# A change to a kernel

A Trainium2 kernel in raw Bass. Each change is traced through the code before it is run; then its result is given, and at the end why.

## The inputs

From the reference program:

~~~python
D_MODEL = 1024
BATCH = 1
SEQ = 256
DEPTH = 2
N_A = DEPTH // 2
N_B = DEPTH - N_A
N_DENSE = (DEPTH + 1) // 2
N_MOE = DEPTH // 2
GLA_HEADS = 4
GLA_DK = D_MODEL // 2 // GLA_HEADS
GLA_DV = D_MODEL // GLA_HEADS
GLA_QK = GLA_HEADS * GLA_DK
GLA_V = GLA_HEADS * GLA_DV
GLA_GATE_RANK = 16
GLA_GATE_NORM = 16.0
GLA_CHUNK = 64
GLA_IN = 2 * GLA_QK + GLA_V + GLA_GATE_RANK + GLA_V
SB_HEADS = 8
SB_HEAD_DIM = D_MODEL // SB_HEADS
SB_BLOCK = 128
FFN_DIM = 2816
N_EXPERTS = 8
TOP_K = 2
EXPERT_DIM = 3584
RMS_EPS = 1e-6
HEAD_DIM = 64
A_HEADS = 16
A_WIDTH = A_HEADS * HEAD_DIM
DILATED_PAIRS = ((128, 1), (512, 4), (2048, 16))
B_HEADS = D_MODEL // (2 * HEAD_DIM)
B_QK_WIDTH = 2 * B_HEADS * HEAD_DIM
B_V_DIM = 2 * HEAD_DIM
B_WIDTH = B_HEADS * B_V_DIM
IN_WIDTHS = (A_WIDTH, A_WIDTH, A_WIDTH, A_WIDTH,
             B_QK_WIDTH, B_QK_WIDTH, B_WIDTH, B_WIDTH,
             D_MODEL, D_MODEL)
IN_TOTAL = sum(IN_WIDTHS)
ROPE_THETA = 500000.0
ROPE_DIM = HEAD_DIM // 4
def setup_inputs(seed=0):
    out = dict(first_inputs(seed))
    for name, value in second_inputs(seed + 1).items():
        if name != "x":
            out[name + "_2"] = value
    return out
def setup_inputs(seed=0):
    import zlib
    import numpy as np
    out = dict(_drawn_inputs(seed))
    spreads = {}
    factors = {'norm_w_2': 3.996, 'lambda_k1_2': 3.127, 'subln_w_2': 8.0}
    for name, (base, spread) in spreads.items():
        noise = np.random.default_rng([zlib.crc32(name.encode()), seed]).standard_normal(out[name].shape)
        drawn = base * np.exp(spread * noise) if base else spread * noise
        out[name] = jnp.asarray(drawn.astype(out[name].dtype))
    for name, factor in factors.items():
        out[name] = (out[name] * factor).astype(out[name].dtype)
    return out
~~~

## The kernel

This version passes the check below. Parts that the changes do not touch are left out, as marked.

~~~python
import math
from contextlib import ExitStack, nullcontext
import concourse.bass as bass
from concourse import mybir
F32 = mybir.dt.float32
F32R = mybir.dt.float32r
I32 = mybir.dt.int32
ALU = mybir.AluOpType
ACT = mybir.ActivationFunctionType
AX = mybir.AxisListType.X
P = 128
D = 1024
S = 256
TT = S // P
KC = D // P
EPS = 1e-6
SUB_EPS = 1e-5
GLA_H, GLA_DK, GLA_DV, GLA_C, GLA_RANK = 4, 128, 256, 64, 16
# ... lines 19 to 25 left out
FC = 256
# ... lines 27 to 29 left out
A_H, A_HD = 16, 64
B_H, B_HD = 8, 64
NEG = -1e30
# ... lines 33 to 35 left out
FIRST, SECOND = slice(0, SLOT // 2), slice(SLOT // 2, SLOT)
RING, RING_WIDE = 2, 4
MOE_RING = 7
G_ATTN0, G_FFN0, G_KV, G_ATTN1, G_FFN1, G_HY0, G_HY1 = (KC * i for i in range(7))
G_BGATE = 7 * KC
G_HEAD = G_BGATE + GLA_H
G_SUB = G_HEAD + 2
# ... lines 43 to 49 stand in the diff
    _n += _w
N_CONST = _n
def room(ctx, nc, name, shape, dt=F32):
    tensor = ctx.enter_context(nc.sbuf_tensor(name, shape, dt))
    rest = -(-(-math.prod(shape[1:]) // 8) * 32) % LINE
    if rest:
        ctx.enter_context(nc.sbuf_tensor(name + "_rest", [P, rest // 4], F32))
    return tensor
class Sem:
    def __init__(self, nc, ctx, name):
        self.sem = ctx.enter_context(nc.semaphore(name))
# ... lines 61 to 63 left out
    def close(self, n):
        self.base += n
class Sems:
# ... lines 67 to 77 left out
    def close(self, **counts):
        for name, n in counts.items():
            self.of[name].close(n)
class Stream:
# ... lines 82 to 90 left out
        self.last = {}
# ... lines 92 to 110 left out
        self.last[name] = n
# ... lines 112 to 131 left out
    def round_tile(self, act, place, memory, landed, value, before, first_half=None):
# ... lines 133 to 136 left out
        if before is not None:
            act.wait_ge(self.used, before)
        self.nc.scalar.activation(self.high[:, place, FIRST], memory[:, FIRST], ACT.Copy).then_inc(self.rounded_first, 1)
        if first_half is not None:
            act.wait_ge(landed, value)
        self.nc.scalar.activation(self.high[:, place, SECOND], memory[:, SECOND], ACT.Copy).then_inc(self.rounded, 1)
    def rest_of_tile(self, dve, place, memory, rounded):
        dve.wait_ge(self.rounded_first, rounded)
        self.nc.vector.tensor_tensor(self.low[:, place, FIRST], memory[:, FIRST], self.high[:, place, FIRST].bitcast(F32),
                                     ALU.subtract).then_inc(self.split_first, 1)
# ... lines 147 to 167 left out
def build(nc, I, out, stop=None, cap=CAP):
    with ExitStack() as ctx:
        K = Core()
        K.nc, K.I, K.ctx, K.cap = nc, I, ctx, cap
        K.block = ctx.enter_context(nc.Block())
        def sb(name, shape, dt=F32):
            return room(ctx, nc, name, shape, dt)
        K.h = sb("h", [P, TT, D])
        K.xT = (sb("xT_high", [P, KC, S], F32R), sb("xT_low", [P, KC, S], F32R))
        K.xn = sb("xn", [P, TT, D])
        K.ring = sb("ring", [P, RING, SLOT])
        high, low = sb("w_high", [P, SPLIT, SLOT], F32R), sb("w_low", [P, SPLIT, SLOT], F32R)
        K.consts = sb("consts_sb", [P, N_CONST])
        K.gains = sb("gains_sb", [P, N_GAINS])
        K.stat, K.sums, K.sums2 = sb("stat", [P, 4, TT]), sb("sums", [P, 2, TT]), sb("sums_again", [P, 2, TT])
        K.rstd, K.rstd1 = sb("rstd", [P, TT]), sb("rstd_first", [P, TT])
        K.bank = [ctx.enter_context(nc.psum_tensor(f"bank{i}", [P, 512], F32)) for i in range(8)]
        K.W = Stream(nc, ctx, "w_", high, low)
        K.s_x00, K.s_x01, K.s_half, K.s_x1, K.s_ident, K.s_consts, K.s_out = (ctx.enter_context(nc.semaphore(n)) for n in ("x_loaded_00", "x_loaded_01", "first_half_landed", "x_loaded_1", "ident_loaded", "consts_loaded", "out_stored"))
        K.mm, K.evac_act, K.evac_dve = (Sem(nc, ctx, n) for n in ("matmul", "evac_act", "evac_dve"))
        K.norm = {n: Sem(nc, ctx, n) for n in ("sumsq", "var", "std", "rstd", "xT_psum", "xT_high", "xT_low", "rowed", "sumsq2", "chain_norm", "std2",
                                               "h_scaled", "scaled_first", "scaled")}
        K.norm["chain"] = K.norm["chain_norm"]
        K.wr = tuple(sb("route_w_" + n, [P, KC, N_EXPERTS], F32R) for n in ("high", "low"))
        K.s_wr_high, K.s_wr_low = (ctx.enter_context(nc.semaphore("route_w_" + n)) for n in ("rounded", "rest"))
        K.gains_twice = sb("gains_twice", [P, KC])
        K.s_twice = ctx.enter_context(nc.semaphore("gains_twice"))
        K.w_router = sb("w_router", [P, KC, N_EXPERTS])
        K.s_router = ctx.enter_context(nc.semaphore("moe_router_loaded"))
        K.s_rows = ctx.enter_context(nc.semaphore("rows_loaded"))
        K.s_rowed = ctx.enter_context(nc.semaphore("rows_times_norm"))
        K.row_of_norm, K.row_last = sb("row_of_norm", [P, D]), sb("row_last", [P, D])
        K.lam_in = sb("lam_in", [P, 2, 4, B_HD])
        K.sems = {}
# ... lines 202 to 206 left out
        K.hy = K.sems
        K.const = lambda name: K.consts[:, C_AT[name][0]:C_AT[name][0] + C_AT[name][1]]
        K.ident = K.const("ident")
        K.slots = [(i, K.ring[:, i, :]) for i in range(RING)]
        before_hybrid = ctx.enter_context(ExitStack())
        wide = room(before_hybrid, nc, "ring_wide", [P, RING_WIDE - RING, SLOT], F32)
        K.slots_wide = K.slots + [(RING + i, wide[:, i, :]) for i in range(RING_WIDE - RING)]
# ... lines 214 to 281 left out
def plan_proj(K, name, n, slots, head=False, given=0):
    at = list(range(K.W.taken, K.W.taken + given))
# ... lines 284 to 293 left out
    K.t_gla = plan_proj(K, "gla_in_tiles", 6, wide, True)
    K.t_gla_out = plan_proj(K, "gla_out_tiles", 2, wide, True)
    K.t_ffn = {u: K.W.plan(wide, tile_parts(I["ffn_tiles"][i])) for i, u in enumerate(step_order(FFN_STEPS))}
    K.t_sb = [K.W.plan(wide, tile_parts(I["sb_in_tiles"][2 * SB_BLOCKS[j][0] + half])) for j, half in tile_order(6, True)]
    K.t_sb_out = plan_proj(K, "sb_out_tiles", 2, wide, True)
def wait_all(eng, waits):
    for sem, n in waits:
# ... lines 301 to 304 left out
class Turn:
    def __init__(self, K, targets, banks, ready):
        self.K, self.targets, self.banks, self.ready, self.nt = K, targets, banks, ready, len(targets)
# ... lines 308 to 312 left out
    def wait(self, eng, name, n):
        eng.wait_ge(self.K.norm[name].sem, self.base[name] + n)
# ... lines 315 to 321 left out
        K = self.K
# ... lines 323 to 330 left out
    def act(self, act, n):
        K = self.K
        for j, (_, dst) in enumerate(self.targets):
            for t in range(TT):
# ... lines 335 to 338 left out
                for c in range(4):
                    last = K.nc.scalar.activation(self.piece(dst[0], n, t, c), K.bank[self.banks[n][t]][:, c * P:(c + 1) * P], ACT.Copy,
                                                  scale=self.gain(j, n, c))
                last.then_inc(K.norm["xT_high"].sem, 1)
    def dve(self, dve, n):
        K = self.K
# ... lines 345 to 353 left out
        K = self.K
# ... lines 355 to 366 left out
        self.K.nc.vector.scalar_tensor_tensor(out=self.K.stat[:, 0, :], in0=self.K.sums[:, 0, :], scalar=EPS * D, in1=self.K.sums[:, 1, :],
                                              op0=ALU.add, op1=ALU.add).then_inc(self.K.norm["var"].sem, 1)
# ... lines 369 to 382 left out
        K = self.K
# ... lines 384 to 391 left out
        K = self.K
# ... lines 393 to 397 left out
        K = self.K
        self.wait(dve, "rowed", 2)
        K.nc.vector.tensor_scalar(K.h[:, 1, 0:512], K.h[:, 1, 0:512], K.rstd[:, 1:2], None, ALU.mult).then_inc(K.norm["scaled"].sem, 1)
        K.nc.vector.scalar_tensor_tensor(out=K.h[:, 1, 512:D], in0=K.h[:, 1, 512:D], scalar=K.rstd[:, 1:2], in1=self.row[:, 512:D],
                                         op0=ALU.mult, op1=ALU.mult).then_inc(K.norm["scaled"].sem, 1)
# ... lines 403 to 411 left out
        K = self.K
# ... lines 413 to 418 left out
        K = self.K
# ... lines 420 to 424 left out
        K, n = self.K, 0
# ... lines 426 to 428 left out
            ins.then_inc(K.norm["chain"].sem, 1)
# ... lines 430 to 436 left out
        K.nc.vector.tensor_scalar(K.stat[:, 2, :], K.stat[:, 2, :], 1.0 / D, EPS, ALU.mult, ALU.add).then_inc(K.norm["chain"].sem, 1)
# ... lines 438 to 441 left out
        K = self.K
        self.wait(dve, "std2", 1)
        K.nc.vector.reciprocal(K.stat[:, 3, :], K.stat[:, 3, :]).then_inc(K.norm["chain"].sem, 1)
# ... lines 445 to 459 left out
        K = self.K
# ... lines 461 to 467 left out
def project(K, blocks, lhs, dst=None, head=None, tail=None, lhs_ready=(), target=lambda j: 0):
# ... lines 469 to 473 left out
    add = dst is None
# ... lines 475 to 557 left out
        last = matmul3(nc, bank[:], tuple(x[:, kk, t * P:(t + 1) * P] for x in lhs), W.operand(place, slice(k * 512, (k + 1) * 512)),
                       start=(kk == 0), stop=(kk == KC - 1))
    return last
def transposes(nc, K, bank, srcs, width=P):
    for j, src in enumerate(srcs):
        last = nc.tensor.transpose(bank[:, j * width:(j + 1) * width], src, K.ident)
    return last
def gla(K, head):
    nc, W, B = K.nc, K.W, K.bank
    first, first_out = K.t_gla[0], K.t_gla_out[0]
# ... lines 568 to 570 left out
    with ExitStack() as ctx:
        def sb(name, shape):
            return room(ctx, nc, name, shape, F32)
        def sem(name):
            return K.ctx.enter_context(nc.semaphore(name))
# ... lines 576 to 586 left out
        rows = sb("gla_rstd_rows", [GLA_RANK, S])
# ... lines 588 to 599 left out
        flat = lambda x: x[:].rearrange("p h s -> p (h s)")
# ... lines 601 to 612 left out
        YT_BANK = {(0, 0): 0, (0, 1): 1, (1, 0): 5, (1, 1): 4}
# ... lines 614 to 620 left out
        with nullcontext(K.block) as block:
# ... lines 622 to 629 left out
            def _(pe):
# ... lines 631 to 668 left out
                def score(g):
# ... lines 670 to 689 left out
                def values(g, t):
                    pe.wait_ge(ev["state"], ev.at("state", states(g, 1 + t)))
                    for hd in heads(g):
                        o = pair(B[O_BANK[g, t]])[:, hd % 2, :]
                        last = nc.tensor.matmul(o, aT[:, hd, t, :], v(t, hd), start=True, stop=True, skip_group_check=True)
                        for half in range(2):
                            n = 2 * t + half
                            if n:
                                last = nc.tensor.matmul(o[half * GLA_C:(half + 1) * GLA_C, :], qd[:, hd, n * GLA_C:(n + 1) * GLA_C], state[:, n - 1, hd, :],
                                                        start=False, stop=True, skip_group_check=True)
                    last.then_inc(ev["values"], 1)
# ... lines 701 to 764 left out
            def _(act):
# ... lines 766 to 779 left out
                def squares(g, t):
                    act.wait_ge(ev["values"], ev.at("values", out_index(g, t)))
                    for hd in heads(g):
                        nc.scalar.activation(K.xn[:, t, hd * GLA_DV:(hd + 1) * GLA_DV], pair(B[O_BANK[g, t]])[:, hd % 2, :], ACT.Square,
                                             accum_out=stat_at(0, g, t, hd % 2)).then_inc(ev["squared"], 1)
# ... lines 785 to 989 left out
        ev.close(exp=2, z=1, ln=1, silu=2, values=4, oT_high=4, head_var=2, head_std=2, squared=8, score=2, qk_turned=4, yb=8, out=3,
                 chain=4, chain_b=2, turned=2, pT=2, masked=2, values_out=6, sigmoid=1, merged=4)
    return tail
def ffn(K, head):
    nc, W, B = K.nc, K.W, K.bank
# ... lines 995 to 1129 left out
    f.close(gu=N, silu=2 * N, hid=2 * N, tp=N, high=N, hT=N, down=3, added=4)
    return tail
def stick_breaking(K, head):
    nc, B, W = K.nc, K.bank, K.W
    W3 = 3 * P
    first, first_out = K.t_sb[0], K.t_sb_out[0]
# ... lines 1136 to 1142 left out
        oT = xq
# ... lines 1144 to 1158 left out
        flat = lambda x, i: x[:, i % 2, :, :].rearrange("p h w -> p (h w)")
# ... lines 1160 to 1204 left out
                        nc.tensor.matmul(z[:, S:W3], kT[:, h, P:S], qT[:, h, P:S], start=True, stop=True).then_inc(e["score"], 1)
# ... lines 1206 to 1219 left out
                def values(i):
                    pe.wait_ge(e["weights"], e.at("weights", i + 1))
                    projected(pe, 4 + i // 2)
                    if i < 2:
                        pe.wait_ge(e["k_out"], e.at("k_out", 4))
                        pe.wait_ge(e["q_out"], e.at("q_out", 4))
                    for g in range(2):
                        h, b, x = 2 * i + g, B[VALUES_BANK[i]][:, g * S:(g + 1) * S], mw[:, i % 2, g, :]
                        v = U[:, :, 2 * D + h * P:2 * D + (h + 1) * P]
                        nc.tensor.matmul(b, v[:, 0, :], x[:, 0:S], start=True, stop=True, skip_group_check=True)
                        last = nc.tensor.matmul(b[:, P:S], v[:, 1, :], x[:, S:W3], start=False, stop=True, skip_group_check=True)
                    last.then_inc(e["values"], 1)
# ... lines 1232 to 1301 left out
                def log(i):
                    act.wait_ge(e["expn"], e.at("expn", i + 1))
                    nc.scalar.activation(flat(la, i), flat(la, i), ACT.Ln, bias=1.0).then_inc(e["ln"], 1)
# ... lines 1305 to 1480 left out
class ExpertSems:
    def __init__(self, nc, ctx, prefix, stream, first, value, scattered_before):
        (self.sel, self.gath, self.xh, self.xg, self.silu, self.hid, self.tp, self.hh, self.hT, self.ya, self.yv, self.gps,
         self.gst, self.sc, self.add, self.half) = (
            ctx.enter_context(nc.semaphore(prefix + n)) for n in
# ... lines 1486 to 1491 left out
def moe(K, head):
# ... lines 1493 to 1499 left out
    with ExitStack() as ctx:
# ... lines 1501 to 1524 left out
        rows = (sb("rows_high", [P, TT, D], F32R), sb("rows_low", [P, TT, D], F32R))
# ... lines 1526 to 1532 left out
        def make_sel(dve, G, pair, slot_numbers):
            for q in range(2):
                for t in range(TT):
                    ins = nc.vector.tensor_scalar(sel[:, t, q * P:(q + 1) * P], slot_numbers, posm[:, t, bass.ds(pair * 2 + q, 1)], None, ALU.is_equal)
# ... lines 1537 to 1655 left out
        def act_run(act, G, n, last_tile, late):
# ... lines 1657 to 1661 left out
            def turned(s):
# ... lines 1663 to 1694 left out
        def dve_run(dve, G, n, last_tile, first_step, third_step, late):
# ... lines 1696 to 1698 left out
            def turned(s):
# ... lines 1700 to 1806 left out
def moe_overflow(K, tail, overflows, table, order, number, slots, run0, make_sel, gather, gathered_act, gathered_dve, scatter, scattered,
# ... lines 1808 to 1828 left out
    with nullcontext(K.block) as block:
# ... lines 1830 to 1860 left out
        def _(act):
# ... lines 1862 to 1868 left out
            def after():
# ... lines 1870 to 1872 left out
                for t in range(TT):
                    act.wait_ge(again_landed, 16 * SPLIT + t + 1)
                    for c in range(4):
                        last = nc.scalar.activation(tail.piece(K.xT[0], 0, t, c), K.bank[tail.banks[0][t]][:, c * P:(c + 1) * P], ACT.Copy,
                                                    scale=tail.gain(0, 0, c))
# ... lines 1878 to 1902 left out
def route(K, posm, gate, table, rows, head, choose):
    nc, B, E = K.nc, K.bank, N_EXPERTS
    with ExitStack() as ctx:
# ... lines 1906 to 1920 left out
        with nullcontext(K.block) as block:
# ... lines 1922 to 1959 left out
            def _(dve):
# ... lines 1961 to 1979 left out
                before = K.const("before").rearrange("p (e f) -> p e f", e=E).unsqueeze(1).broadcast_to([P, TT, E, E])
# ... lines 1981 to 2013 left out
QA, KA, VA, ZA, QB, KB, VB, ZB, GA, GB = range(10)
# ... lines 2015 to 2022 left out
class Beside:
# ... lines 2024 to 2039 left out
    def act(self, act, v):
        K, j = self.K, v // 2
        if v % 2:
            act.wait_ge(K.mm.sem, K.mm.at(j + 1))
            K.nc.scalar.activation(self.dst(j, 0), self.banks[0][:], ACT.Copy,
                                   scale=1.0 if j in self.unscaled else K.rstd[:, 0:1]).then_inc(K.evac_act.sem, 1)
# ... lines 2046 to 2056 left out
    def close(self):
        for sem in (self.K.mm, self.K.evac_act, self.K.evac_dve):
            sem.close(self.n)
# ... lines 2060 to 2069 left out
def hybrid(K, layer, head):
# ... lines 2071 to 2075 left out
    W3 = 3 * P
# ... lines 2077 to 2090 left out
    with ExitStack() as ctx:
# ... lines 2092 to 2095 left out
        lam = sb("lam", [P, 8], ctx=ctx)
        hs = sb("headstat", [P, 4, TT * B_H], ctx=ctx)
        ya = tuple(sb(f"yaT_{half}", [P, KC, S], F32R, ctx) for half in ("high", "low"))
        kT, qT = sb("kT", [P, KC, S]), sb("qT", [P, KC, S])
        sc = sb("sc", [P, 2, 2, W3])
        pc = sb("pc", [P, 2, W3])
        pT = sb("pT", [P, 2, W3])
        rope_tmp = sb("rope_tmp", [P, 1024])
        nm = sb("negmax", [P, 2, 2, 2])
        den = sb("den", [P, TT, A_H])
        den2 = sb("den2", [P, 2, 2, 2])
        rden = sb("rden", [P, TT, A_H])
        scale2 = sb("scale2", [P, 2, 2, 2])
# ... lines 2109 to 2114 stand in the diff
        def section(sections, where=lambda s: s):
            return lambda j, t: sec(where(sections[j // 2]))[:, t, 512 * (j % 2):512 * (j % 2 + 1)]
        def wait(eng, name, n):
            eng.wait_ge(E[name].sem, E[name].at(n))
        def close(**counts):
            for name, n in counts.items():
                E[name].close(n)
        def turn_pair(q, k, g, banks):
            for src, b in ((sec(q), banks[0]), (sec(k), banks[1])):
                transposes(nc, K, B[b], [src[:, t, c * P:(c + 1) * P] for c in (2 * g, 2 * g + 1) for t in range(TT)]).then_inc(E["qk_turned"].sem, 1)
        def take_q(act, dst, g, n, bank):
            wait(act, "qk_turned", 2 * n + 1)
            nc.scalar.activation(dst(2, 2 * g), B[bank][:], ACT.Copy).then_inc(E["q_out"].sem, 1)
        def take_k(dve, dst, g, n, bank):
            wait(dve, "qk_turned", 2 * n + 2)
            nc.vector.tensor_copy(dst(2, 2 * g), B[bank][:]).then_inc(E["k_out"].sem, 1)
        def scores(bank, q, k, c, row):
            q, k = q(1, c)[row:row + 64, :], k(1, c)[row:row + 64, :]
            nc.tensor.matmul(bank[:, 0:P], q[:, 0:P], k[:, 0:P], start=True, stop=True)
            return nc.tensor.matmul(bank[:, P:W3], q[:, P:S], k, start=True, stop=True)
        PARTS = ((0, slice(0, P)), (1, slice(P, W3)))
        project(K, K.t_before_a, K.xT, section(BEFORE_A), head=head)
        beside = Beside(K, K.t_beside_a, section(BESIDE_A), (B[6], B[7]))
        PAIR_AT = {-1: 0, 2: 1, 5: 2, 8: 3}
        PAIR_BANKS = ((4, 3), (4, 3), (4, 3), (4, 2))
        PAIR_B_AT = {15: (0,), 16: (1,), 17: (2, 3)}
# ... lines 2141 to 2147 stand in the diff
        with nullcontext(K.block) as block:
            @block.sync
            def _(sync):
                W.issue(sync)
            @block.tensor
            def _(pe):
                def two_scores(h):
                    if h % 4 == 0:
                        wait(pe, "q_out", h // 4 + 1)
                        wait(pe, "k_out", h // 4 + 1)
                    if h:
                        wait(pe, "masked", 2 * h)
                    q, k = a_q(1, h // 2), a_k(1, h // 2)
                    for t, cols in PARTS:
                        for m in range(2):
                            rows = slice(64 * m, 64 * m + 64)
                            last = nc.tensor.matmul(B[SCORE_BANK[m]][:, cols], q[rows, t * P:(t + 1) * P], k[rows, 0:(t + 1) * P], start=True, stop=True)
                            if t:
                                last.then_inc(E["score"].sem, 1)
                def turn(h):
                    wait(pe, "weights", h + 1)
                    if h:
# ... lines 2170 to 2187 stand in the diff
                        wait(pe, "roped", 1)
                    if i in PAIR_AT:
                        g = PAIR_AT[i]
                        if g:
                            wait(pe, "q_out", g)
                            wait(pe, "k_out", g)
# ... lines 2194 to 2205 stand in the diff
                            wait(pe, "first_out", 3)
                        elif g == 3:
                            wait(pe, "masked", 2 * A_H)
                        else:
                            wait(pe, "q_out", NP + g)
                            wait(pe, "k_out", NP + g)
                        turn_pair(QB, KB, g, PAIR_B_BANKS[g])
                    if i >= 0:
                        beside.pe(pe, i + 1)
            @block.scalar
            def _(act):
                def exp(h):
# ... lines 2218 to 2228 stand in the diff
                        take_q(act, a_q, PAIR_AT[i], PAIR_AT[i], PAIR_BANKS[PAIR_AT[i]][0])
                    if 0 <= i < A_H:
                        exp(i)
                    if 0 <= i - 2 < A_H:
                        out(i - 2)
                    for g in PAIR_B_AT.get(i, ()):
                        take_q(act, b_q, g, NP + g, PAIR_B_BANKS[g][0])
                    if i in SILU_AT:
                        z = SILU_AT[i]
# ... lines 2238 to 2240 left out
                        nc.scalar.activation(sec(z), sec(z), ACT.Silu).then_inc(E["silu"].sem, 1)
                    if i == LAM_AT:
                        wait(act, "lam_dot", 2)
                        nc.scalar.activation(lam[:, 2:4], lam[:, 0:2], ACT.Exp).then_inc(E["lam_exp"].sem, 1)
                    beside.act(act, i + 1)
            @block.vector
            def _(dve):
                def chain(ins):
                    ins.then_inc(E["chain"].sem, 1)
                    E["chain"].close(1)
                    dve.wait_ge(E["chain"].sem, E["chain"].base)
                def mask(h):
                    wait(dve, "score", h + 1)
                    if h >= 2:
                        wait(dve, "weights", h - 1)
                    for t, cols in PARTS:
                        nc.vector.tensor_tensor_reduce(out=sc[:, h % 2, 0, cols], in0=B[SCORE_BANK[h % 2]][:, cols], in1=K.const("dilneg")[:, cols],
                                                       scale=-(A_HD ** -0.5), scalar=3e38, op0=ALU.add, op1=ALU.min,
                                                       accum_out=nm[:, h % 2, 0, t:t + 1]).then_inc(E["masked"].sem, 1)
# ... lines 2260 to 2285 stand in the diff
                    rope(nc, nc.vector, chain, heads(i), K.const("cos"), K.const("sin"), tmp)
                dve.sem_inc(E["roped"].sem, 1)
                for i in range(-1, STEPS_A - 1):
                    if i in PAIR_AT:
                        take_k(dve, a_k, PAIR_AT[i], PAIR_AT[i], PAIR_BANKS[PAIR_AT[i]][1])
                    if 0 <= i < A_H:
                        mask(i)
                    if 0 <= i - 1 < A_H:
                        weigh(i - 1)
                    if i in OUT_AT:
# ... lines 2296 to 2305 stand in the diff
                            nc.vector.tensor_tensor_reduce(out=lam_in[:, 2 * j, :], in0=lam_in[:, 2 * j, :], in1=lam_in[:, 2 * j + 1, :], scale=1.0,
                                                           scalar=0.0, op0=ALU.mult, op1=ALU.add, accum_out=lam[:, j:j + 1]).then_inc(E["lam_dot"].sem, 1)
                    if i == LAM_AT + 1:
                        wait(dve, "lam_exp", 1)
                        nc.vector.scalar_tensor_tensor(out=lam[:, 4:5], in0=lam[:, 3:4], scalar=-lam_init, in1=lam[:, 2:3],
                                                       op0=ALU.add, op1=ALU.subtract).then_inc(E["lam"].sem, 1)
                    beside.dve(dve, i + 1)
            @block.gpsimd
            def _(pool):
                def chain(ins):
                    ins.then_inc(E["chain_b"].sem, 1)
                    E["chain_b"].close(1)
                    pool.wait_ge(E["chain_b"].sem, E["chain_b"].base)
                pool.wait_ge(K.s_consts, 16)
                heads = lambda i: sec(i).rearrange("p t (h c) -> p t h c", c=B_HD)
                for i in (QB, KB):
                    n = 2 * (BESIDE_A.index(i) + 1)
                    pool.wait_ge(K.evac_act.sem, K.evac_act.at(n))
                    pool.wait_ge(K.evac_dve.sem, K.evac_dve.at(n))
                    rope(nc, nc.gpsimd, chain, heads(i), K.const("cos"), K.const("sin"), rope_tmp)
# ... lines 2326 to 2332 stand in the diff
        proj_a = sec(KB)[:, :, 0:512]
        beside = Beside(K, K.t_beside_b + [K.t_beside_b[-1] + 2], lambda j, t: in_gates(j, t) if j < 4 else proj_a[:, t, :], (B[6], B[7]),
                        [K.xT] * 4 + [ya], (4,))
        STEPS_B = B_H + 3
        YA_AT, GROUP_AT = {1: 0, 2: 1, 3: 2, 4: 3}, 9
        flat = lambda b: b[:].rearrange("p (k n) -> p k n", k=4)
# ... lines 2339 to 2341 left out
        def variance(dve, g, squared):
            wait(dve, "squared", squared)
            nc.vector.tensor_scalar(group(1, g), group(0, g), 1.0 / (2 * B_HD), SUB_EPS, ALU.mult, ALU.add).then_inc(E["head_var"].sem, 1)
        def weigh_heads(dve, chain, g, std):
            wait(dve, "head_std", std)
            chain(nc.vector.reciprocal(group(3, g), group(2, g)))
            wait(dve, "silu", 0)
            for t in range(TT):
                for h in range(4 * g, 4 * g + 4):
                    o, i = slice(h * P, (h + 1) * P), t * B_H + h
                    ins = nc.vector.scalar_tensor_tensor(out=ob[:, t, o], in0=ob[:, t, o], scalar=hs[:, 3, i:i + 1], in1=sec(ZB)[:, t, o],
                                                         op0=ALU.mult, op1=ALU.mult)
            ins.then_inc(E["yb"].sem, 1)
        with nullcontext(K.block) as block:
# ... lines 2356 to 2359 left out
            def _(pe):
                def score(h):
                    for m in range(2):
                        if h:
                            wait(pe, "masked", 4 * (h - 1) + 2 * m + 2)
                        scores(B[m], b_q, b_k, h, 64 * m).then_inc(E["score"].sem, 1)
                def turn(h):
                    wait(pe, "weights", h + 1)
                    if h:
                        wait(pe, "pT", h)
                    transposes(nc, K, B[2], [pc[:, h % 2, i * P:(i + 1) * P] for i in range(3)]).then_inc(E["turned"].sem, 1)
                def values(h):
                    wait(pe, "pT", h + 1)
                    if h >= 2:
                        wait(pe, "values_out", h - 1)
                    b, v = B[3 + h % 2], sec(VB)[:, :, h * P:(h + 1) * P]
# ... lines 2376 to 2388 stand in the diff
                        score(i)
                    if 0 <= i - 2 < B_H:
                        turn(i - 2)
# ... lines 2392 to 2398 stand in the diff
                        beside.pe(pe, tile_at.index(i))
            @block.scalar
            def _(act):
                def exp(h):
                    for m in range(2):
                        for t, cols in PARTS:
                            wait(act, "masked", 4 * h + 2 * m + t + 1)
                            nc.scalar.activation(sc[:, h % 2, m, cols], sc[:, h % 2, m, cols], ACT.Exp, bias=nm[:, h % 2, m, t:t + 1],
                                                 scale=-1.0, accum_out=den2[:, h % 2, m, t:t + 1]).then_inc(E["exp"].sem, 1)
                def out(h):
                    wait(act, "turned", h + 1)
                    if h >= 2:
                        wait(act, "values", h - 1)
                    nc.scalar.activation(pT[:, h % 2, :], B[2][:, 0:W3], ACT.Copy).then_inc(E["pT"].sem, 1)
                def square(h):
                    wait(act, "values_out", h + 1)
                    if h >= 4:
                        wait(act, "squared", 2 * (h - 3))
                    for t in range(TT):
                        nc.scalar.activation(squares[:, 2 * (h % 4) + t, :], ob[:, t, h * P:(h + 1) * P], ACT.Square,
                                             accum_out=hs[:, 0, t * B_H + h:t * B_H + h + 1]).then_inc(E["squared"].sem, 1)
                squares = rope_tmp[:].rearrange("p (n c) -> p n c", c=P)
                for i in range(STEPS_B):
                    if i < B_H:
                        exp(i)
                    if 0 <= i - 2 < B_H:
                        out(i - 2)
                    if 0 <= i - 3 < B_H:
# ... lines 2427 to 2434 stand in the diff
                    if i in tile_at:
                        beside.act(act, tile_at.index(i))
            @block.vector
            def _(dve):
                def chain(ins):
                    ins.then_inc(E["chain"].sem, 1)
                    E["chain"].close(1)
                    dve.wait_ge(E["chain"].sem, E["chain"].base)
                def mask(h):
                    if h >= 2:
                        wait(dve, "weights", h - 1)
                    for m in range(2):
                        wait(dve, "score", 2 * h + m + 1)
                        for t, cols in PARTS:
                            nc.vector.tensor_tensor_reduce(out=sc[:, h % 2, m, cols], in0=B[m][:, cols], in1=K.const("causal")[:, cols],
                                                           scale=-(B_HD ** -0.5), scalar=3e38, op0=ALU.add, op1=ALU.min,
                                                           accum_out=nm[:, h % 2, m, t:t + 1]).then_inc(E["masked"].sem, 1)
                def combine(h):
                    p = h % 2
                    wait(dve, "exp", 4 * h + 4)
                    chain(nc.vector.reciprocal(scale2[:, p, :, :], den2[:, p, :, :]))
                    chain(nc.vector.tensor_scalar(scale2[:, p, 1, :], scale2[:, p, 1, :], lam[:, 4:5], None, ALU.mult))
                    if h >= 2:
                        wait(dve, "turned", h - 1)
                    for t, cols in PARTS:
                        ins = nc.vector.tensor_scalar(sc[:, p, 1, cols], sc[:, p, 1, cols], scale2[:, p, 1, t:t + 1], None, ALU.mult)
                    chain(ins)
                    for t, cols in PARTS:
                        ins = nc.vector.scalar_tensor_tensor(out=pc[:, p, cols], in0=sc[:, p, 0, cols], scalar=scale2[:, p, 0, t:t + 1],
                                                             in1=sc[:, p, 1, cols], op0=ALU.mult, op1=ALU.add)
                    ins.then_inc(E["weights"].sem, 1)
                def out(h):
                    wait(dve, "values", h + 1)
                    nc.vector.tensor_copy(ob[:, :, h * P:(h + 1) * P], B[3 + h % 2][:, 0:S].rearrange("p (t c) -> p t c", t=TT)).then_inc(E["values_out"].sem, 1)
                for i in range(STEPS_B):
                    if i < B_H:
                        mask(i)
                    if 0 <= i - 3 < B_H:
                        out(i - 3)
                    if 0 <= i - 1 < B_H:
# ... lines 2475 to 2482 stand in the diff
                        weigh_heads(dve, chain, 0, 1)
# ... lines 2484 to 2490 stand in the diff
        if layer == 0:
            plan_hybrid(K, 1)
            tail = Turn(K, [(K.gains[:, G_HY0 + KC:G_HY0 + 2 * KC], K.xT)], ((0, 1), (4, 5)), lambda n, t: (K.evac_dve.sem, turned_base + 2 * n + t + 1))
        else:
            last = LastNorm(K, lambda n, t: (K.evac_dve.sem, turned_base + 2 * n + t + 1), K.row_last)
        turned_base = K.evac_dve.base
# ... lines 2497 to 2504 left out
        with nullcontext(K.block) as block:
# ... lines 2506 to 2509 left out
            def _(pe):
                def turn(src, j, bank):
                    t, hf = j // 2, j % 2
                    transposes(nc, K, B[bank], [src[:, t, (4 * hf + c) * P:(4 * hf + c + 1) * P] for c in range(4)]).then_inc(E["turned"].sem, 1)
# ... lines 2514 to 2524 left out
                wait(pe, "pT", 0)
# ... lines 2526 to 2532 left out
                wait(pe, "k_out", 2)
# ... lines 2534 to 2536 left out
                wait(pe, "k_out", 4)
# ... lines 2538 to 2544 left out
                wait(pe, "k_out", 6)
# ... lines 2546 to 2550 left out
                wait(pe, "k_out", 8)
# ... lines 2552 to 2554 left out
            def _(act):
                def high(dst, j, bank, n, **scale):
                    wait(act, "turned", n)
                    nc.scalar.activation(cols(dst[0], j), flat(B[bank]), ACT.Copy, **scale).then_inc(E["q_out"].sem, 1)
                wait(act, "head_var", 2)
                nc.scalar.activation(group(2, 1), group(1, 1), ACT.Sqrt).then_inc(E["head_std"].sem, 1)
                for v in range(len(tiles)):
                    W.prepare(act, "act", first + v + 1 + SPLIT)
                    if v == 0:
                        wait(act, "lam", 1)
# ... lines 2565 to 2585 left out
            def _(dve):
                def chain(ins):
                    ins.then_inc(E["chain"].sem, 1)
                    E["chain"].close(1)
                    dve.wait_ge(E["chain"].sem, E["chain"].base)
# ... lines 2591 to 2606 left out
                for v, (name, n, half) in enumerate(tiles):
# ... lines 2608 to 2615 left out
                    if v == 0:
                        wait(dve, "lam", 1)
# ... lines 2618 to 2662 left out
def step_tiles(w_gate, w_up, w_down, n):
    import numpy as np
    out = []
    for kind, c in step_order(n):
        if kind == "dn":
            t = np.asarray(w_down)[c * FC:(c + 1) * FC].reshape(2, P, D).transpose(1, 0, 2)
        else:
            rows, cols = slice(*((0, 512) if kind == "guA" else (512, 1024))), slice(c * FC, (c + 1) * FC)
# ... lines 2671 to 2673 left out
def weight_tiles(inputs):
# ... lines 2675 to 2696 left out
    arrays["gla_w_lr"] = np.ascontiguousarray(np.asarray(I["gla_w_in"][0])[:, c0:c0 + GLA_RANK].reshape(KC, P, GLA_RANK).transpose(1, 0, 2))
    return arrays
def constants():
    import numpy as np
    i = np.arange(P)
    f = lambda x: np.asarray(x, np.float32)
    t, s = i[:, None], i[None, :]
    tab = {"ident": t == s, "glamask": (t <= s) & (t // GLA_C == s // GLA_C), "later": t > s, "ones": np.ones((P, P)),
           "upto": t <= s, "slots": np.broadcast_to(np.arange(1, 2 * P + 1), (P, 2 * P))}
    if CAP < P:
        tab["slots"] = np.broadcast_to(np.concatenate([np.where(i < CAP, i + 1, -1), i + 1 + CAP]), (P, 2 * P))
    tab["sbmask"] = np.concatenate([t < s, np.ones((P, P)), t < s], 1)
# ... lines 2709 to 2716 stand in the diff
    tab["cos"], tab["sin"] = lay(np.cos(ang)), lay(np.sin(ang))
    e = np.arange(8)
    tab["before"] = np.broadcast_to((e[None, :] < e[:, None]).reshape(1, 64), (P, 64))
    consts = np.ascontiguousarray(np.concatenate([f(tab[n]) for n, _ in _CONST], 1))
    reset = f(np.arange(GLA_H * S) % GLA_C != 0).reshape(1, -1)
    return consts, reset
def kernel(**inputs):
    import numpy as np
# ... lines 2725 to 2727 left out
    arrays = {n: np.ascontiguousarray(inputs[n]) for n in INPUTS}
    arrays["ffn_norm_1"] = np.ascontiguousarray(np.asarray(inputs["ffn_norm"])[1])
# ... lines 2730 to 2744 left out
~~~

## The check

Each version is built for the chip and then run in the instruction-level simulator with its race detector on. The run must end, and the outputs must be finite and agree with the reference within bounds. A version can fail by a data race, a semaphore race, a deadlock, NaN or inf, wrong values, a read of memory that it has not written, or a refusal by the build. The simulator fills memory that was never written with NaN and refuses most reads of bytes that still belong to an earlier tile. The race detector takes semaphore waits and drains, with what follows from them, as order. Queue order serves between TensorE's matmuls and transposes, except in the row-tile case below; on another engine it does not order a compute instruction's write after an earlier compute instruction's read, whatever the distance. It also counts as data races, when nothing orders them, two engines on one PSUM bank and 32-partition quadrant, reads included; two matmuls from different row tiles of one tiling mode into one bank and quadrant; and two Pool instructions in which different Q7 cores both read or both write the same 16 partitions, the cores being counted from each operand's start partition. A wait on an engine's compute instruction covers its earlier compute instructions. Most reads of SBUF or PSUM bytes last written under another tensor's name are refused, padding included.

## Change 1, to the kernel above

~~~diff
--- before.py
+++ after.py
@@ -43,7 +43,7 @@
 G_LAST = G_SUB + 2
 N_GAINS = G_LAST + KC
 _CONST = [("ident", P), ("glamask", P), ("later", P), ("ones", P), ("sbmask", 384), ("upto", P), ("slots", 2 * P),
-          ("causal", 384), ("dilneg", 384), ("dilcount", 384), ("cos", 16), ("sin", 16), ("before", 64)]
+          ("causal", 384), ("dilneg", 384), ("cos", 16), ("sin", 16), ("before", 64)]
 C_AT, _n = {}, 0
 for _name, _w in _CONST:
     C_AT[_name] = (_n, _w)
@@ -2109,6 +2109,7 @@
         lam_in = K.lam_in[:, layer]
         sec = lambda i: U[:, :, SECTION_AT[i] * D:(SECTION_AT[i] + 1) * D]
         E = K.hy
+        oT = K.xn[:].rearrange("p t d -> p (t d)").rearrange("p (c s) -> p c s", c=KC)
         def chunks(x):
             return lambda n, c: x[:, c:c + n, :].rearrange("p c s -> p (c s)")
         a_q, a_k, b_q, b_k = chunks(qT), chunks(kT), chunks(qT), chunks(kT)
@@ -2141,7 +2142,7 @@
         PAIR_B_BANKS = ((4, 2), (4, 2), (4, 2), (0, 5))
         SCORE_BANK = (0, 5)
         OUT_AT = {7: 0, 11: 1, 14: 2, 18: 3}
-        LAM_AT, SILU_AT, FIRST_OUT_AT = 6, {12: ZA, 16: ZB}, 13
+        LAM_AT, SILU_AT = 6, {12: ZA, 16: ZB}
         NP = len(PAIR_AT)
         STEPS_A = A_H + 4
         assert STEPS_A == 2 * beside.n
@@ -2170,18 +2171,23 @@
                         wait(pe, "pT", h)
                     transposes(nc, K, B[1], [pc[:, h % 2, i * P:(i + 1) * P] for i in range(3)]).then_inc(E["turned"].sem, 1)
                 def values(h):
-                    wait(pe, "pT", h + 1)
+                    wait(pe, "pT", h + 2)
                     if h == 4:
                         wait(pe, "k_out", 3)
                     if h == 8:
                         wait(pe, "k_out", NP)
                     if h in (8, 12):
                         wait(pe, "first_out", h // 4 - 1)
-                    bank, v = B[2 + h // 4 % 2], sec(VA)[:, :, h * 64:(h + 1) * 64]
-                    first_cols, second_cols = (slice(S * t + (h % 4) * 64, S * t + (h % 4 + 1) * 64) for t in range(TT))
-                    nc.tensor.matmul(bank[:, first_cols], pT[:, h % 2, 0:P], v[:, 0, :], start=True, stop=True)
-                    nc.tensor.matmul(bank[:, second_cols], pT[:, h % 2, P:S], v[:, 0, :], start=True, stop=False)
-                    nc.tensor.matmul(bank[:, second_cols], pT[:, h % 2, S:W3], v[:, 1, :], start=False, stop=True).then_inc(E["values"].sem, 1)
+                    bank = B[2 + h // 4 % 2]
+                    for s_block in range(TT):
+                        for m in range(2):
+                            v = sec(VA)[:, s_block, (h + m) * 64:(h + m + 1) * 64]
+                            rows, at = slice(64 * m, 64 * m + 64), S * (h // 2 % 2)
+                            if s_block == 0:
+                                nc.tensor.matmul(bank[rows, at:at + S], v, pT[:, m, 0:S], start=True, stop=False, skip_group_check=True)
+                            else:
+                                last = nc.tensor.matmul(bank[rows, at + P:at + S], v, pT[:, m, S:W3], start=False, stop=True, skip_group_check=True)
+                    last.then_inc(E["values"].sem, 1)
                 beside.pe(pe, 0)
                 for i in range(-1, STEPS_A - 1):
                     if i == -1:
@@ -2194,12 +2200,12 @@
                         if g == 3:
                             wait(pe, "first_out", 1)
                         turn_pair(QA, KA, g, PAIR_BANKS[g])
+                    if 0 <= i - 4 < A_H and i % 2 == 0:
+                        values(i - 4)
                     if 0 <= i < A_H and i % 2 == 0:
                         two_scores(i)
                     if 0 <= i - 2 < A_H:
                         turn(i - 2)
-                    if 0 <= i - 3 < A_H:
-                        values(i - 3)
                     for g in PAIR_B_AT.get(i, ()):
                         if g == 0:
                             wait(pe, "roped_b", 1)
@@ -2218,11 +2224,11 @@
                     for t, cols in PARTS:
                         wait(act, "masked", 2 * h + t + 1)
                         nc.scalar.activation(sc[:, h % 2, 0, cols], sc[:, h % 2, 0, cols], ACT.Exp, bias=nm[:, h % 2, 0, t:t + 1],
-                                             scale=-1.0).then_inc(E["exp"].sem, 1)
+                                             scale=-1.0, accum_out=den[:, t, h:h + 1]).then_inc(E["exp"].sem, 1)
                 def out(h):
                     wait(act, "turned", h + 1)
                     if h >= 2:
-                        wait(act, "values", h - 1)
+                        wait(act, "values", h // 2)
                     nc.scalar.activation(pT[:, h % 2, :], B[1][:, 0:W3], ACT.Copy).then_inc(E["pT"].sem, 1)
                 for i in range(-1, STEPS_A - 1):
                     if i in PAIR_AT:
@@ -2260,26 +2266,14 @@
                 def weigh(h):
                     if h >= 2:
                         wait(dve, "turned", h - 1)
+                    wait(dve, "exp", 2 * h + 2)
+                    chain(nc.vector.reciprocal(rden[:, :, h:h + 1], den[:, :, h:h + 1]))
                     for t, cols in PARTS:
-                        wait(dve, "exp", 2 * h + t + 1)
-                        ins = nc.vector.tensor_tensor_reduce(out=pc[:, h % 2, cols], in0=sc[:, h % 2, 0, cols], in1=K.const("dilcount")[:, cols],
-                                                             scale=1.0, scalar=0.0, op0=ALU.mult, op1=ALU.add, accum_out=den[:, t, h:h + 1])
-                        if t == 0:
-                            chain(ins)
+                        ins = nc.vector.tensor_scalar(pc[:, h % 2, cols], sc[:, h % 2, 0, cols], rden[:, t, h:h + 1], None, ALU.mult)
                     ins.then_inc(E["weights"].sem, 1)
                 def out(g):
-                    wait(dve, "weights", 4 * g + 4)
-                    chain(nc.vector.reciprocal(rden[:, :, 4 * g:4 * g + 4], den[:, :, 4 * g:4 * g + 4]))
-                    wait(dve, "values", 4 * g + 4)
-                    nc.vector.tensor_tensor(K.xn[:, :, S * g:S * (g + 1)].rearrange("p t (h c) -> p t h c", c=64),
-                                            B[2 + g % 2][:].rearrange("p (t h c) -> p t h c", t=TT, c=64),
-                                            rden[:, :, 4 * g:4 * g + 4].unsqueeze(3).broadcast_to([P, TT, 4, 64]), ALU.mult).then_inc(E["first_out"].sem, 1)
-                def gated(g):
-                    wait(dve, "first_out", 2 * g + 2)
-                    wait(dve, "silu", 1)
-                    for t in range(TT):
-                        y = K.xn[:, t, 512 * g:512 * (g + 1)]
-                        nc.vector.tensor_tensor(y, y, sec(ZA)[:, t, 512 * g:512 * (g + 1)], ALU.mult).then_inc(E["ya"].sem, 1)
+                    wait(dve, "values", 2 * g + 2)
+                    nc.vector.tensor_copy(oT[:, 2 * g:2 * g + 2, :].rearrange("p c s -> p (c s)"), B[2 + g % 2][:]).then_inc(E["first_out"].sem, 1)
                 heads = lambda i: sec(i).rearrange("p t (h c) -> p t h c", c=A_HD)
                 tmp = sc[:].rearrange("p a b w -> p (a b w)")
                 for i in (QA, KA):
@@ -2296,10 +2290,6 @@
                         out(OUT_AT[i])
                     for g in PAIR_B_AT.get(i, ()):
                         take_k(dve, b_k, g, NP + g, PAIR_B_BANKS[g][1])
-                    if i == FIRST_OUT_AT:
-                        gated(0)
-                    if i == STEPS_A - 2:
-                        gated(1)
                     if i == LAM_AT - 1:
                         dve.wait_ge(K.s_rows, 160)
                         for j in range(2):
@@ -2326,7 +2316,7 @@
                 pool.sem_inc(E["roped_b"].sem, 1)
         beside.close()
         close(roped=1, roped_b=1, qk_turned=2 * KC, q_out=KC, k_out=KC, score=A_H, masked=2 * A_H, exp=2 * A_H, weights=A_H, turned=A_H,
-              pT=A_H, values=A_H, silu=2, first_out=4, ya=4, lam_dot=2, lam_exp=1, lam=1)
+              pT=A_H, values=A_H // 2, silu=2, first_out=4, lam_dot=2, lam_exp=1, lam=1)
         ob = sec(QB)
         gates = {GA: VA, GB: ZA}
         in_gates = section(BESIDE_B, gates.get)
@@ -2376,13 +2366,11 @@
                     nc.tensor.matmul(b[:, 0:P], pT[:, h % 2, 0:P], v[:, 0, :], start=True, stop=True)
                     nc.tensor.matmul(b[:, P:S], pT[:, h % 2, P:S], v[:, 0, :], start=True, stop=False)
                     nc.tensor.matmul(b[:, P:S], pT[:, h % 2, S:W3], v[:, 1, :], start=False, stop=True).then_inc(E["values"].sem, 1)
-                def turn_ya(j):
-                    wait(pe, "ya", 0)
+                def turn_za(j):
                     if j:
-                        wait(pe, "k_out", j)
-                    t, hf = j // 2, j % 2
-                    transposes(nc, K, B[5], [K.xn[:, t, (4 * hf + c) * P:(4 * hf + c + 1) * P] for c in range(4)]).then_inc(E["qk_turned"].sem, 1)
-                for name in ("q_out", "k_out", "first_out"):
+                        wait(pe, "ya", j)
+                    transposes(nc, K, B[5], [sec(ZA)[:, t, c * P:(c + 1) * P] for c in (2 * j, 2 * j + 1) for t in range(TT)]).then_inc(E["qk_turned"].sem, 1)
+                for name in ("q_out", "k_out", "first_out", "silu"):
                     wait(pe, name, 0)
                 for i in range(STEPS_B):
                     if i < B_H:
@@ -2392,7 +2380,7 @@
                     if 0 <= i - 3 < B_H:
                         values(i - 3)
                     if i in YA_AT:
-                        turn_ya(YA_AT[i])
+                        turn_za(YA_AT[i])
                     if i in tile_at:
                         if tile_at.index(i) == 8:
                             wait(pe, "k_out", 4)
@@ -2427,8 +2415,8 @@
                         square(i - 3)
                     if i in YA_AT:
                         j = YA_AT[i]
-                        wait(act, "qk_turned", j + 1)
-                        nc.scalar.activation(cols(ya[0], j), flat(B[5]), ACT.Copy).then_inc(E["q_out"].sem, 1)
+                        wait(act, "ya", j + 1)
+                        nc.scalar.activation(ya[0][:, 2 * j:2 * j + 2, :], oT[:, 2 * j:2 * j + 2, :], ACT.Copy).then_inc(E["q_out"].sem, 1)
                     if i == GROUP_AT:
                         wait(act, "head_var", 1)
                         nc.scalar.activation(group(2, 0), group(1, 0), ACT.Sqrt).then_inc(E["head_std"].sem, 1)
@@ -2475,8 +2463,14 @@
                         combine(i - 1)
                     if i in YA_AT:
                         j = YA_AT[i]
+                        wait(dve, "qk_turned", j + 1)
+                        y = oT[:, 2 * j:2 * j + 2, :].rearrange("p c s -> p (c s)")
+                        nc.vector.tensor_tensor(y, B[5][:], y, ALU.mult).then_inc(E["ya"].sem, 1)
+                    if i - 1 in YA_AT:
+                        j = YA_AT[i - 1]
                         wait(dve, "q_out", j + 1)
-                        nc.vector.tensor_tensor(cols(ya[1], j), flat(B[5]), cols(ya[0], j).bitcast(F32), ALU.subtract).then_inc(E["k_out"].sem, 1)
+                        nc.vector.tensor_tensor(ya[1][:, 2 * j:2 * j + 2, :], oT[:, 2 * j:2 * j + 2, :], ya[0][:, 2 * j:2 * j + 2, :].bitcast(F32),
+                                                ALU.subtract).then_inc(E["k_out"].sem, 1)
                     if i == GROUP_AT - 1:
                         variance(dve, 0, 8)
                     if i == GROUP_AT:
@@ -2484,7 +2478,7 @@
                     if i in tile_at:
                         beside.dve(dve, tile_at.index(i))
         beside.close()
-        close(score=2 * B_H, masked=4 * B_H, exp=4 * B_H, weights=B_H, turned=B_H, pT=B_H, values=B_H, values_out=B_H, squared=TT * B_H, qk_turned=4, q_out=4, k_out=4)
+        close(score=2 * B_H, masked=4 * B_H, exp=4 * B_H, weights=B_H, turned=B_H, pT=B_H, values=B_H, values_out=B_H, squared=TT * B_H, qk_turned=4, ya=4, q_out=4, k_out=4)
         attention.close()
         yb = tuple(sb(f"ybT_{half}", [P, KC, S], F32R, ctx) for half in ("high", "low"))
         merged, gate_a, gate_b = sec(VB), sec(VA), sec(ZA)
@@ -2709,8 +2703,7 @@
     dist = np.concatenate([t - s, t + P - s, t - s], 1)
     tab["causal"] = np.where(dist >= 0, 0.0, NEG)
     count = sum(((dist >= 0) & (dist <= w) & (dist % d == 0)).astype(int) for w, d in ((128, 1), (512, 4), (2048, 16)))
-    tab["dilcount"] = count
-    tab["dilneg"] = np.where(count > 0, 0.0, NEG)
+    tab["dilneg"] = np.where(count > 0, A_HD ** 0.5 * np.log(np.maximum(count, 1)), NEG)
     inv = np.float32(1.0) / np.float32(500000.0) ** (np.arange(0, 16, 2, dtype=np.float32) / np.float32(16))
     ang = np.arange(S, dtype=np.float32)[:, None] * inv[None, :]
     lay = lambda a: a.reshape(TT, P, 8).transpose(1, 0, 2).reshape(P, 16)
~~~

### Trace

1. Hunks in order.
- `_CONST` loses `dilcount` (384 columns).
- `oT` is a new [P, 8, 256] view of `K.xn`.
- `FIRST_OUT_AT` goes.
- Block A `values` takes head pairs, `v` stationary and `pT` moving, into banks 2/3 at partitions 0-63 and 64-127, with one `values` increment per pair.
- The `values` call moves to even i, head i-4, ahead of `two_scores`.
- `exp` gains `accum_out=den`.
- Scalar `out` waits for `values` h // 2.
- `weigh` normalises by `rden`. Vector `out` copies the bank to `oT`. `gated` goes, with its calls.
- The closes become `values=A_H // 2` with no `ya` in A, and `ya=4` in block B.
- Block B: `turn_za` transposes `sec(ZA)` into bank 5, vector multiplies it into `oT`, scalar copies that to `ya[0]`, and vector subtracts one step later.
- `dilneg` now holds 8·log(count).

2. Mask arithmetic. `mask` forms (score + dilneg)·(-1/8), the order that the causal NEG entries also need: a masked entry becomes +1.25e29 and loses the min. With 8·log(count) the result is -(score/8 + log count). Exp with scale -1 and bias min gives count·exp(score/8) over a common factor, and its sum is the old weighted denominator. The diagonal has count 3, so den is never zero. `np.maximum(count, 1)` avoids log 0.

3. `den` and `rden`. Does weigh(h) read unwritten bytes? Scalar writes `den[:, t, h]` for t = 0, 1 and the wait is `exp` 2h+2, so both are written. The reciprocal is chained before `tensor_scalar` uses `rden`. `pc[:, h % 2]` waits for `turned` h-1, which is turn(h-2). `sc` is rewritten by mask(h+2) after `weights` h+1, past the last read in weigh(h).

4. Shapes in `values`. `pc` blocks are (t0,s0), (t1,s0), (t1,s1). Transposed, `pT[:, m, 0:S]` is s0 by t0,t1 and `S:W3` is s1 by t1. Block 0 writes 256 columns and block 1 adds to `at+P:at+S`. Output is 64 by 256 or 64 by 128, with K = 128 on both operands. The head is h+m with h even, so its `pT` slot is m. Partition 64m+c at columns S·(h//2 % 2) is feature chunk h//2, and out(g) copies chunks 2g, 2g+1 into `oT`. The layout agrees.

5. Accumulation bits. Per the Trainium skill's PSUM page, a first matmul clears the bank's bits only in the quadrants written. m=0 starts quadrants 0-1 and m=1 starts 2-3, so neither clears the other before the s_block 1 adds. The next pair starts at the other 256 columns when the former pair is complete, and data stay. All four matmuls use the full row range, so these are column tiles, not different row tiles.

6. Counts in block A. i = 4: values(0) waits for `pT` 2, from scalar steps 2 and 3. Scalar step 4, out(2), waits for `values` 1, issued first on PE at step 4, and for `turned` 3 later in that step. i = 6: values(2) needs `pT` 4 (scalar step 5), and out(4) needs `values` 2. i = 18: values(14) needs `pT` 16 (scalar step 17). Eight increments match `A_H // 2`. out(2) and out(3) overwrite slots that pair 0 read, both after `values` 1. No cycle.

7. Banks 2 and 3. Vector out(0) at step 7 waits for `values` 2 (PE step 6), and pair g=3 at step 8 waits for `first_out` 1 before writing bank 2. values(4), step 8, bank 3, waits for `k_out` 3. values(8), step 12, has `k_out` 4 and `first_out` 1. out(1) at step 11 needs `values` 4 (PE step 10). values(12), step 16, has `first_out` 2. out(2) at vector step 14 needs `values` 6, given by PE step 14, whose own need is `pT` 12 from scalar step 13. Pair B g=0 at step 15 writes bank 2, with `first_out` 3 printed there. out(3), step 18, needs 8. All reads are fenced.

8. Could skipping odd steps lose a condition on h? The tests are h == 4, 8, 12, all even, so each still fires.

9. Block B, `oT` in place. Vector step 1 waits for `qk_turned` 1; PE reached that after `first_out`, 0, which stands for all four copies. So vector's own writes of `oT` are ordered before its read. Bank 5 holds (c, t) blocks for c = 2j, 2j+1, in the column order of `oT`. One PSUM and one SBUF input is legal. Bank 5's earlier reader, take_k of g=3, is covered by `k_out`, 0. The next `turn_za` waits for `ya` j, and vector alone reads the bank.

10. High and low. Scalar waits for `ya` j+1, writes `ya[0]`, increments `q_out`. Vector at the next step waits for `q_out` j+1, which follows `ya`, so the read of the product is ordered too. The last subtract is at step 5; the projection of `ya` waits for `k_out` 4 at visit 8, which falls at step 8 or later. In these waits scalar step i waits for vector step i, vector for PE step i and scalar step i-1, and PE for vector step i-1. The chain goes forward only.

11. `sec(ZA)` lives longer: `gates` sends GB to ZA, and beside tiles evacuate there in block B. Can one overwrite before turn_za(3) at PE step 4? If GB is the second section, its first tile is j=2, evacuated at visit 5, after the matmuls of visits 4 and 5. Visit v falls at step v or later, and at step 4 `turn_za` precedes `beside.pe`. Scalar's wait on `K.mm.at(j + 1)` thus covers the transposes. The order within `BESIDE_B` and `tile_at` are left out; GB first would overwrite ZA at visit 1. `BESIDE_B` is unprinted, though the keys of `gates` list GA first. The silu of ZA itself is covered by `silu`, 0 on PE.

12. `ya` semaphore: four increments in B, closed by 4, none in A, so bases stay true for layer 1. `qk_turned`, `q_out` and `k_out` each keep 4 in B. `K.xn` takes no new bytes, and the constants shrink.

13. Weighing. No fault follows from the printed lines. The riskiest new access is the late PE read of `sec(ZA)` beside the GB evacuation, closed for scalar's half by `act.wait_ge(K.mm.sem, K.mm.at(j + 1))` given GA before GB, and for vector's half by its wait for `qk_turned` j+1. The forecast is a pass, with doubt left on that unseen order.

Verdict before the run: it passes the check (chance of passing: 84 in 100).

### Result

The version passed the check. It also gave the right result on a Trainium2 chip.

## Why change 1 passed

A near version deadlocked:

~~~text
DeadlockException: Deadlock detected!
simulate(): machine quiescent with 14 timeline(s) still parked — deadlock:
  Core 0: PE waits for DVE, DVE waits for PE.
  The program has branches, so an instruction said to be still to come may never run.
  Core 0: PE is stuck at I-20677 (EventSemaphore, just before kernel.py:563): weights (Sem143) is 22 and must be >= 23. DVE I-21186 (TensorScalarPtr, kernel.py:2451) would add 1, but comes 7 instructions after I-21175, where DVE is stuck; 29 more instructions would add to it.
  Core 0: DVE is stuck at I-21175 (TensorCopy, kernel.py:2456): values (Sem146) is 20 and must be >= 28. PE I-20684 (Matmult, kernel.py:2368) would add 1, but comes 6 ins
~~~

From that version to this one:

~~~diff
--- before.py
+++ after.py
@@ -2317,5 +2317,5 @@
         beside.close()
         close(roped=1, roped_b=1, qk_turned=2 * KC, q_out=KC, k_out=KC, score=A_H, masked=2 * A_H, exp=2 * A_H, weights=A_H, turned=A_H,
-              pT=A_H, values=A_H, silu=2, first_out=4, lam_dot=2, lam_exp=1, lam=1)
+              pT=A_H, values=A_H // 2, silu=2, first_out=4, lam_dot=2, lam_exp=1, lam=1)
         ob = sec(QB)
         gates = {GA: VA, GB: ZA}
~~~

The easiest place to break is the semaphore bookkeeping when `values` goes from one increment per head to one per head pair. Block A now calls `values(i - 4)` only for even i, 8 times, with a single `last.then_inc(E["values"].sem, 1)` each. `values=A_H // 2` closes 8, so the base equals the real count when block B begins.

The near version closes `values=A_H`, 16 against 8 real increments, which leaves the base 8 too high. Block B's vector `out` then runs `wait(dve, "values", h + 1)` against that base. The message shows the excess: `values` is 20 and must be >= 28, a gap of 8. So the true count for that head had already arrived.

DVE stops at that TensorCopy, before the `combine` that would raise `weights` from 22 to 23. PE waits for 23, in `turn`, before it can issue the next `values`. Likely this is layer 0, with DVE in `out(0)` and PE in `turn(2)`: 30 increments of `weights` remain, 6 in this block and 24 in the next layer. The message does not name the heads.

The rule, that each close must equal the increments made where a later wait uses the new base, comes from the code (`self.base += n`) and the message. The near version on a chip: not run.

The trace in hindsight. The forecast was right. Step 6 decided it: "Eight increments match `A_H // 2`" is the count that the near version breaks, though the trace did not follow what a wrong close would do. Recounted: values(14) at step 18 needs `pT` 16 from scalar step 17; out(2) at step 14 needs `values` 6; the last subtract is at step 5; the excess in the near version is 16 - 8 = 8. Step 11 rested on left-out lines, the order in `BESIDE_B` and `tile_at`. The passes in the simulator and on the chip give no sign of trouble there, but do not show that order. Step 2's order of scale and add was inferred from the causal mask; the right values agree with it.

To carry over. When a change makes a semaphore count pairs instead of heads, recount its increments per block and compare them with the amount passed to `close`, then check the first wait of the next block that uses the new base.
